# A change to a kernel

A Trainium2 kernel in raw Bass. Each change is traced through the code before it is run; then its result is given, and at the end why.

## The inputs

From the reference program:

~~~python
D_MODEL = 1024
BATCH = 1
SEQ = 512
DEPTH = 1
MEM_LEN = 256
FOX_HEADS = 8
FOX_HEAD_DIM = 64
DSA_HEADS = 8
DSA_HEAD_DIM = 64
IDX_HEADS = 8
IDX_DIM = 64
MEM_HEADS = 4
MEM_HEAD_DIM = 128
BRANCH_WIDTH = 512
N_BRANCHES = 3
D_FF = 2816
ROPE_THETA = 10000.0
Q_BLOCK = 128
TOPK_MAX = 256
EPS = 1e-6
SPLIT_SIZES = (
    BRANCH_WIDTH, BRANCH_WIDTH, BRANCH_WIDTH,
    FOX_HEADS,
    BRANCH_WIDTH, DSA_HEAD_DIM, DSA_HEAD_DIM,
    IDX_HEADS * IDX_DIM, IDX_DIM, IDX_HEADS,
    BRANCH_WIDTH,
    N_BRANCHES * D_MODEL,
)
SPLIT_POINTS = tuple(int(v) for v in np.cumsum(SPLIT_SIZES)[:-1])
D_IN = int(sum(SPLIT_SIZES))
HEAD_DIM = 64
N_HEADS_A = 8
N_KV_A = 2
N_HEADS_B = 8
N_KV_B = 2
WIDTH_A = N_HEADS_A * HEAD_DIM
WIDTH_B = N_HEADS_B * HEAD_DIM
MIX_WIDTH = WIDTH_A + WIDTH_B
WINDOW = 128
GRID_W = 64
D_FF_2 = ((8 * D_MODEL + 3 * 256 - 1) // (3 * 256)) * 256
IN_COLS = (N_HEADS_A + 2 * N_KV_A + N_HEADS_B + 2 * N_KV_B) * HEAD_DIM
def setup_inputs(seed=0):
    out = dict(first_inputs(seed))
    for name, value in second_inputs(seed + 1).items():
        if name != "x":
            out[name + "_2"] = value
    return out
def setup_inputs(seed=0):
    import zlib
    import numpy as np
    out = dict(_drawn_inputs(seed))
    spreads = {}
    factors = {'ffn1_norm': 3.6,
     'mix_norm': 3.261,
     'mem_norm': 8.0,
     'fox_q_norm': 8.0,
     'fox_k_norm': 8.0,
     'dsa_q_norm': 8.0,
     'dsa_k_norm': 8.0,
     'mem_q_norm': 8.0,
     'mem_k_norm': 8.0,
     'ffn2_norm': 5.041,
     'sink_b_2': 64.0,
     'norm_mix_pre_2': 7.77,
     'q_norm_a_2': 8.0,
     'k_norm_a_2': 8.0,
     'group_norm_a_2': 8.0,
     'group_norm_b_2': 8.0,
     'norm_mix_post_2': 8.0,
     'norm_ffn_pre_2': 8.0,
     'norm_ffn_post_2': 8.0}
    for name, (base, spread) in spreads.items():
        noise = np.random.default_rng([zlib.crc32(name.encode()), seed]).standard_normal(out[name].shape)
        drawn = base * np.exp(spread * noise) if base else spread * noise
        out[name] = __import__('jax').numpy.asarray(drawn.astype(out[name].dtype))
    for name, factor in factors.items():
        out[name] = (out[name] * factor).astype(out[name].dtype)
    return out
~~~

## The kernel

This version passes the check below. Parts that the changes do not touch are left out, as marked.

~~~python
from contextlib import ExitStack
import concourse.bass as bass
from concourse import mybir
ALU = mybir.AluOpType
ACT = mybir.ActivationFunctionType
AX = mybir.AxisListType
F32 = mybir.dt.float32
F32R = mybir.dt.float32r
I32 = mybir.dt.int32
P = 128
D = 1024
S = 512
# ... lines 13 to 34 left out
G_FQ, G_FK, G_DQ, G_DK, G_MQ, G_MK, G_QA, G_KA, G_BF = range(72, 81)
N_GAIN = 82
C_ID, C_ONE, C_BLK, C_ROT, C_CAUSAL, C_UP, C_LOW, C_FREQ, C_SIGN = (
# ... lines 38 to 46 left out
U_BR = U_GATE + 24
# ... lines 48 to 59 left out
SPL = 2
def two_blocks(nc, t, out):
    ctx = ExitStack()
    with ctx:
# ... lines 64 to 86 left out
        gain = place("gain", [P, N_GAIN + 2])
# ... lines 88 to 105 left out
        ones = const[:, C_ONE:C_ONE + P]
# ... lines 107 to 165 left out
        MASKED_K = tiles("k0h", "k0l", "k1h", "k1l")
# ... lines 167 to 184 left out
        ist, _ = lay("i_", i_at, MASKED_K + (("qh", [P, 4, S]), ("ql", [P, 4, S])))
# ... lines 186 to 216 left out
        raw_x = at("raw_x", [P, 5, S], b2a)
# ... lines 218 to 223 left out
        oub_hi = at("oub_hi", [P, 4, S], u_at + 16384, F32R)
# ... lines 225 to 231 left out
        bank = [ctx.enter_context(nc.psum_tensor(f"bank{i}", [P, S], F32)) for i in range(8)]
# ... lines 233 to 236 left out
        g_sq, g_add, g_sum, g_std, g_rec, g_hi, g_lo, g_half = (
            sem("g_" + n) for n in ("sq", "add", "sum", "std", "rec", "hi", "lo", "half"))
        c_two, g_raw = sem("c_two"), sem("g_raw")
        p_raw, fin_t, fin_hi, fin_lo = sem("p_raw"), sem("fin_t"), sem("fin_hi"), sem("fin_lo")
        mem_sq, mem_add, mem_sum, mem_std, mem_rec, mem_t, mem_hi, mem_lo = (
            sem("mem_" + n) for n in ("sq", "add", "sum", "std", "rec", "t", "hi", "lo"))
        hi_done = sem("hi_done")
        split_ready, low_quarter = sem("split_ready"), sem("low_quarter")
# ... lines 245 to 249 left out
        t_sq, t_add, t_std, t_rec, t_gain = (sem("t_" + n) for n in ("sq", "add", "std", "rec", "gain"))
        h_turned, h_kept, x_pool = sem("h_turned"), sem("h_kept"), sem("x_pool")
        sq_add, sq_pair = sem("sq_add"), sem("sq_pair")
# ... lines 253 to 255 left out
        n_sq, n_acc, n_std, n_rec, n_t, n_hi, n_lo = (
            sem("n_" + n) for n in ("sq", "acc", "std", "rec", "t", "hi", "lo"))
        f_gate, f_up, f_silu, f_prod, f_hi, f_lo, f_tile, f_out = (
            sem("f_" + n) for n in ("gate", "up", "silu", "prod", "hi", "lo", "tile", "out"))
        h_sq, h_raw, h_sum, h_std, h_rec, h_out = (
            sem("h_" + n) for n in ("sq", "raw", "sum", "std", "rec", "out"))
# ... lines 262 to 290 left out
        def _(sp):
# ... lines 292 to 297 left out
            def unit(u, slot, dst, src):
                if not (isinstance(u, int) and u < RAW):
                    free = value(u - RAW + 1)
                    sp.wait_ge(split_ready, 1)
                    sp.wait_ge(split_ready, free)
# ... lines 303 to 370 left out
            for i in range(8):
                slot, ab, mp = (U_WO2 + i) % RAW, i // 4, i % 4
                sp.wait_ge(split_ready, U_WO2 + i - RAW + 1)
# ... lines 374 to 386 left out
        N_F1, N_MIX, N_F2, N_PRE, N_POST, N_FPRE = range(6)
# ... lines 388 to 390 left out
        H_MEM, H_FOX, H_DQ, H_B2 = 1, 9, 17, 21
# ... lines 392 to 397 left out
        def square_of(ni, c):
            if ni == N_FPRE:
                return mo[:, c, :] if c else bank[5][:]
            if ni == N_POST:
                return W[2 + c]
            return W[(0, 1, 4, 5, 6, 7, 8, 9)[c] if ni in (N_MIX, N_PRE) else c % 2]
        def total_of(ni):
            return W[6 if ni == N_POST else 3]
        HEAD_SQ = W[7], W[9], W[0], W[1], W[0]
        X_OF = 0, 1, 4, 0, 1
        X_OF_B = 2, 3, 4, 2, 3
        def group_sq(g):
            return sq_a[:, int(g == 0), :] if g < 4 else raw_x[:, int(g > 4), :]
# ... lines 411 to 430 left out
        def steps_of(heads):
            steps = []
            n = 0
            for h, job in enumerate(heads):
# ... lines 435 to 470 left out
        mem_heads = [{"st": st, "keys": memory, "q": (st["qh"], st["ql"]), "k": (st["kh"], st["kl"]),
# ... lines 472 to 474 left out
                     for i, st in enumerate((mst, mst2, mst, mst2))]
        fox_heads = []
        for p, st in enumerate((fst, fst2, fst, fst2)):
# ... lines 478 to 486 left out
        ROPE_ORDER = "a0", "a1", "a2", "a3", "a4", "b0", "b1", "b2", "b3", "b4"
# ... lines 488 to 499 left out
        b2_ends = [last_step(b2_steps, 2 * g + 1) for g in range(KC)]
        S_BANKS, T_BANKS, O_BANKS, DEN_BANK = (0, 1), (2, 3, 4), (6, 7), 5
        SUM_BANK = 4
        I_BANKS = 0, 1, 6
        MEM_BANKS, FOX_BANKS = ((0,), (2, 3), (6,), 7), ((0,), (2, 3), (6, 7), None)
        AUX, Q_BANK, K_BANK = 1, 4, 5
        FIN_BANKS = 2, 6
# ... lines 507 to 513 stand in the diff
            steps = [x for x, n in enumerate(n for head in FILLS for n in head) for _ in range(n)]
            return steps[k - FIRST_FILL]
        DSA_BANKS = (0,), (2, 3), (6, 7), None
        SIDE_BANKS = 4, 5, 1
        FIRST_SIDE, SIDE_START = 13, 18
        def side_of(x):
            return 2 - x % 2
        def side_step(chunk):
# ... lines 522 to 530 left out
        def _(pool):
# ... lines 532 to 537 left out
            def split(u, k, count):
                first = isinstance(u, int) and u < SPL
                loaded = value(loaded_value, count)
                used = value(used_value, u - SPL + 1)
# ... lines 542 to 545 left out
                s = k % SPL
                pool.tensor_scalar(w_hi[:, s, :], raw[:, k, :], 1.0, 1.0, ALU.mult, ALU.mult).then_inc(hi_done, 1)
                pool.wait_ge(hi_done, u + 1)
                for quarter in range(4):
                    c = slice(quarter * 2 * P, (quarter + 1) * 2 * P)
                    pool.tensor_tensor(w_lo[:, s, c], raw[:, k, c], w_hi[:, s, c].bitcast(F32),
                                       ALU.subtract).then_inc(low_quarter if quarter < 3 else split_ready, 1)
# ... lines 553 to 558 left out
            def one(u):
                split(u, u % RAW, landed(u))
            def run(a, b):
                while a < b and a % RAW:
                    one(a)
# ... lines 564 to 570 left out
                for u in range(a, b):
                    one(u)
# ... lines 573 to 586 left out
            def forget_rows():
                pool.wait_ge(a_o, A_FOX[3])
                pool.wait_ge(split_ready, U_FOX + 6)
# ... lines 590 to 593 left out
            def mem_and_fox():
                for u in range(U_MEM, U_MEM + 6):
                    one(u)
                steps = steps_of(mem_heads)
                for i in range(4):
                    u = U_MEM + 4 * (i + 1)
                    one(u + 2)
                    low_part(A_MEM, mem_heads, steps[2 * i])
                    low_part(A_MEM, mem_heads, steps[2 * i + 1])
                    for k in (3, 4, 5):
                        one(u + k)
                steps = steps_of(fox_heads)
                for p in range(4):
# ... lines 607 to 610 left out
                    one(u + 2)
                    for k in (1, 2, 3):
                        low_part(A_FOX, fox_heads, steps[8 * p + k])
                    one(u + 3)
                    for k in (4, 5, 6, 7):
                        low_part(A_FOX, fox_heads, steps[8 * p + k])
                    for k in (4, 5):
                        one(u + k)
            for u in range(RAW):
                one(u)
            run(RAW, U_PREP)
            for u in range(U_PREP, U_MEM):
                one(u)
# ... lines 624 to 630 left out
            def split_slowly(u):
                k, s = u % RAW, u % SPL
                pool.wait_ge(raw_loaded[k], landed(u))
                pool.wait_ge(unit_done, u - SPL + 1)
                pool.tensor_scalar(w_hi[:, s, :], raw[:, k, :], 1.0, 1.0, ALU.mult, ALU.mult).then_inc(hi_done, 1)
                yield
                pool.wait_ge(hi_done, u + 1)
                for quarter in range(4):
                    c = slice(quarter * 2 * P, (quarter + 1) * 2 * P)
                    pool.tensor_tensor(w_lo[:, s, c], raw[:, k, c], w_hi[:, s, c].bitcast(F32),
                                       ALU.subtract).then_inc(low_quarter if quarter < 3 else split_ready, 1)
                    yield
            def dsa_side():
                for u in (U_BR + 2, U_BR + 3):
                    one(u)
# ... lines 646 to 648 left out
                rest = iter(())
                for x, step in enumerate(dsa_steps):
# ... lines 651 to 653 left out
                    next(rest, None)
                    if x in begun:
                        for _ in rest:
                            pass
                        rest = split_slowly(U_BR + 4 + begun.index(x))
                        next(rest)
                for _ in rest:
                    pass
                one(U_BR + 9)
            for u in range(U_GATE + 6, U_BR + SPL):
                one(u)
# ... lines 665 to 668 left out
            for u in range(U_B2, U_B2 + SPL):
                one(u)
            for st in (ast, bst):
                for name in ("k0h", "k1h", "k0l", "k1l"):
                    last = pool.memset(st[name][:].bitcast(F32), 0.0)
            last.then_inc(k_empty, 1)
            for u in range(U_B2 + SPL, U_B2 + B2_AHEAD + SPL):
                one(u)
            emptied = {fill_step(KC * k + KC - 1): U_B2 + B2_AHEAD + k for k in range(10)}
            def scale_half(m):
                pool.wait_ge(g_rec, 1)
# ... lines 680 to 692 stand in the diff
                one(u)
            def add_squares(a, b):
                pool.wait_ge(n_sq, N_POST * KC + b + 1)
                first, second = square_of(N_POST, a), square_of(N_POST, b)
                pool.tensor_tensor(first, first, second, ALU.add).then_inc(sq_add, 1)
# ... lines 698 to 705 stand in the diff
                pool.tensor_tensor(hT[:, c, :], hT[:, c, :], W[4 + c % 2], ALU.add).then_inc(x_pool, 1)
            run(U_GU3 + SPL, N_UNITS)
            for b in range(POOL_ENDS):
                pool.wait_ge(t_gain, b + 1)
                pool.tensor_tensor(ended(b), ended(b), kept(b), ALU.add).then_inc(out_pool, 1)
        @block.tensor
        def _(pe):
            def weights(u, c):
                if c == 6:
                    pe.wait_ge(split_ready, u + 1)
                elif c % 2 == 0:
                    pe.wait_ge(low_quarter, 3 * u + c // 2 + 1)
            def unit_mm(u, outs, rhs_hi, rhs_lo, n=S, per=None, before=None):
                slot = per[0] if per else 0
                if not isinstance(u, int):
                    pe.wait_ge(split_ready, u + 1)
# ... lines 722 to 741 left out
            def sum_total(ni, b):
                pe.wait_ge(n_acc, ni * KC + KC - 1)
                pe.matmul(bank[b][:], ones, total_of(ni), start=True, stop=True).then_inc(n_acc, 1)
# ... lines 745 to 757 left out
            def mem_mean():
                pe.wait_ge(m_ready, 4)
                pe.wait_ge(mem_add, 4)
                pe.matmul(bank[4][:, 0:MEM], ones, m_mean, start=True, stop=True).then_inc(mem_sum, 1)
# ... lines 762 to 768 left out
            def two_panels(u, slots, banks, ni):
                def chunk(k, c):
                    b, slot = bank[banks[k]], slots[k]
# ... lines 772 to 793 left out
            def ffn(fi, u0, ni):
# ... lines 795 to 831 left out
                def down(j, slot, start, stop):
                    pe.wait_ge(split_ready, d0 + j + 1)
# ... lines 834 to 848 left out
                pe.wait_ge(split_ready, d0 + FT - 1)
# ... lines 850 to 856 left out
                for x, (m, k) in enumerate(order):
                    if (m, k) == (0, 1):
                        pe.wait_ge(split_ready, d0 + FT)
# ... lines 860 to 865 left out
            def head_sum(i, b, sq, m, n=S):
                pe.wait_ge(h_sq, i + 1)
                pe.matmul(bank[b][:, 0:n], m, sq[:, 0:n], start=True, stop=True).then_inc(h_sum, 1)
# ... lines 869 to 992 left out
            def prep():
# ... lines 994 to 1020 left out
                for c in chunks(U_DV, 4, *early):
                    if c == 3:
                        pe.wait_ge(h_std, H_DK + 1)
# ... lines 1024 to 1031 left out
            def turn_key(j):
                pe.wait_ge(a_max, A_MEM[0] + (j + 2) * TT)
                if j == 1:
                    pe.wait_ge(h_out, H_DK + 1)
                rotate(0, (ik, dk)[j][:])
            def mem_panels(i):
# ... lines 1038 to 1058 left out
                for c in chunks(u + 2, Q_BANK, m_hi, m_lo, MEM):
                    if c == 4:
                        pe.wait_ge(h_std, h + 1)
# ... lines 1062 to 1064 left out
                for c in chunks(u + 3, K_BANK, *U):
                    if c == 6:
                        pe.wait_ge(h_std, h + 2)
                        values(VR_MEM + i, AUX, W[1], MT)
                    yield
            def fox_panels(p):
# ... lines 1071 to 1085 left out
                for c in chunks(u + 2, Q_BANK, *U):
                    if c == 2:
                        pe.wait_ge(h_std, h + 1)
# ... lines 1089 to 1091 left out
                for c in chunks(u + 3, K_BANK, *U):
                    if c == 3:
                        pe.wait_ge(h_std, h + 2)
# ... lines 1095 to 1186 left out
            def later_gates():
                for n in range(4, 24):
# ... lines 1189 to 1192 left out
                    for c in chunks(U_GATE + n, 2 + n % 4, *U):
# ... lines 1194 to 1197 left out
                        if n == 23 and c == 1:
                            pe.wait_ge(h_std, H_DQ + 4)
                            pe.wait_ge(p_raw, 5)
                            turn_values(6, dvT)
                        if n in DQ_TURNS and c == 4:
                            j = DQ_TURNS.index(n)
                            pe.wait_ge(h_out, H_DQ + j + 1)
# ... lines 1205 to 1207 left out
            def branch_mm(x, c, o):
# ... lines 1209 to 1211 left out
                if c < 3:
                    pe.wait_ge(low_quarter, 3 * u + c + 1)
                else:
                    pe.wait_ge(split_ready, u + 1)
# ... lines 1216 to 1262 left out
            def dsa_branch():
                pe.wait_ge(a_max, A_B2[0])
                pe.wait_ge(b_add, 8)
                banks = 0, 1, 4, 5, 2, 3, 6, 7
# ... lines 1267 to 1289 left out
            def out_mm(b, slot, m, c, hi):
                j, o = c % 4, bank[b][:]
                a = j * 2 * P + m % 2 * P
                pe.matmul(o, w_hi[:, slot, a:a + P], hi[:, j, :], start=j == 0, stop=False)
                pe.matmul(o, w_hi[:, slot, a:a + P], ou_lo[:, c, :], start=False, stop=False)
                return pe.matmul(o, w_lo[:, slot, a:a + P], hi[:, j, :], start=False, stop=j == 3)
            def fillers():
                def bank_free(name):
                    if name == "qa3":
                        pe.wait_ge(r_raw, RR_B2 + 1)
                    elif name == "qb0":
                        pe.wait_ge(qa_raw, 4)
                    elif name == "qb1":
                        pe.wait_ge(qa_raw, 5)
                    elif name == "qb3":
# ... lines 1305 to 1312 left out
                for m, c in A_HALF:
                    yield
                    u = U_WO2 + m // 2
                    if c == 0:
                        pe.wait_ge(split_ready, u + 1)
# ... lines 1318 to 1321 left out
                    pe.wait_ge(g_lo, c + 1)
                    last = out_mm(Q_BANK + m % 2, u % SPL, m, c, oua_hi)
                    if c == 3:
                        last.then_inc(unit_done if m % 2 else g_half, 1)
            def turn_a(a, b=AUX):
                pe.wait_ge(h_out, H_B2 + a + 1)
                rotate(b, raw_x[:, X_OF[a], :])
            def turn_b(j):
                pe.wait_ge(r_raw, RR_B2 + j + 1)
                rotate(AUX, raw_x[:, X_OF_B[j], :])
            def sum_a(a, b):
                head_sum(H_B2 + a, b, HEAD_SQ[a], blk64)
            def mixer_in():
# ... lines 1335 to 1340 left out
                for c in b2_panel("qa0"):
                    pass
# ... lines 1343 to 1347 left out
                for c in b2_panel("qa1"):
                    if c == 2:
                        sum_a(0, 6)
                    if c == 5:
                        pe.wait_ge(h_std, H_B2 + 1)
                        sum_a(1, 6)
                pe.wait_ge(v_raw, VR_B2 + 1)
                for c in b2_panel("kb"):
# ... lines 1356 to 1358 left out
                    if c == 4:
                        turn_a(0, 7)
                    if c == 6:
                        pe.wait_ge(h_std, H_B2 + 2)
                        sum_a(2, 6)
                pe.wait_ge(qa_raw, 3)
                for c in b2_panel("qa2"):
                    if c == 6:
                        pe.wait_ge(r_out, rope_no("a0") + 1)
                        turn_a(1, 7)
                fill = fillers()
                next(fill)
                scores, scores_t, values_mm = attention(A_B2, b2_heads, B2_BANKS)
                go_on(fill, 3)
                for qt in range(TT):
                    scores(0, qt)
                    go_on(fill, 1)
                    if qt == 0:
                        pe.wait_ge(h_std, H_B2 + 3)
                        sum_a(3, 6)
                def values_b():
                    pe.wait_ge(r_out, rope_no("b1") + 1)
                    values(VR_B2 + 1, AUX, W[1])
                def group_sum_a():
                    pe.wait_ge(r_out, rope_no("b3") + 1)
                    pe.wait_ge(g_add, 3)
                    pe.matmul(bank[AUX][:], ones, sq_a[:, 1, :], start=True, stop=True).then_inc(g_sum, 1)
                def aux_free(name, step):
                    pe.wait_ge(r_out, rope_no(name) + 1)
# ... lines 1388 to 1395 stand in the diff
                    28: values_b,
                    32: lambda: (pe.wait_ge(s_lo, s_no("vb") + 1), turn_b(2)),
                    41: lambda: aux_free("b2", lambda: turn_b(3)),
                    46: group_sum_a,
                    52: lambda: (pe.wait_ge(g_std, 1), turn_b(4)),
                }
                for x, (h, i, kb, t, b) in enumerate(b2_steps):
# ... lines 1403 to 1406 left out
                    go_on(fill, min(1, FILLS[h][i]))
# ... lines 1408 to 1412 left out
                    go_on(fill, FILLS[h][i] - 1)
                    if more:
                        scores(h + 1, 2 * i - 1)
                for h, i, kb, t, b in b2_steps[-PV_LAG:]:
                    if kb is not None:
                        values_mm(h, i, kb, b)
                for _ in fill:
                    pass
            mixer_in()
# ... lines 1422 to 1435 stand in the diff
                    if m == 1:
                        pe.wait_ge(a_o, A_B2[3] + 16)
                        pe.wait_ge(g_add, 6)
                        pe.matmul(bank[6][:], ones, raw_x[:, 0, :], start=True, stop=True).then_inc(g_sum, 1)
                for m in range(4, KC):
                    v = u + m // 2
                    if m >= 6:
                        pe.wait_ge(res, KC + m - 5)
                    for c in range(4, 8):
                        if c < 7:
                            pe.wait_ge(low_quarter, 3 * v + c - 3)
                        else:
# ... lines 1448 to 1461 stand in the diff
            ffn(2, U_GU3, N_FPRE)
        @block.scalar
        def _(act):
            def copy(out_, in_, s, **kw):
                act.activation(out_, in_, ACT.Copy, **kw).then_inc(s, 1)
            def load_root():
                act.activation(root_one[:, 0:1], ones[:, 0:1], ACT.Sqrt)
# ... lines 1469 to 1472 left out
            def square_in(ni, c, src):
                if c >= 2 and ni not in (N_MIX, N_PRE, N_POST, N_FPRE):
                    act.wait_ge(n_acc, ni * KC + max(1, c - 2))
                act.activation(square_of(ni, c), src[:, c, :], ACT.Square).then_inc(n_sq, 1)
            def gained_hi(ni, g0, ready, b=SUM_BANK, eager=True, hi=u_hi):
                def square(c):
                    square_in(ni, c, hT)
                for c in range(KC):
                    ready(c)
                    act.activation(hi[:, c, :], hT[:, c, :], ACT.Identity, scale=gain[:, g0 + c:g0 + c + 1]).then_inc(n_hi, 1)
# ... lines 1483 to 1494 left out
            def third_high():
                for c in range(KC):
# ... lines 1497 to 1500 left out
                    act.activation(u_hi[:, c, :], hT[:, c, :], ACT.Identity,
                                   scale=gain[:, G_FPRE2 + c:G_FPRE2 + c + 1]).then_inc(n_hi, 1)
# ... lines 1503 to 1542 left out
            def head_square(i, u, b, sq, rw, n=S):
                act.wait_ge(unit_done, u + 1)
                act.activation(sq[:, 0:n], bank[b][:, 0:n], ACT.Square).then_inc(h_sq, 1)
                copy(rw[:, 0:n], bank[b][:, 0:n], h_raw)
            def head_std(i, b, sq, width, n=S):
                act.wait_ge(h_sum, i + 1)
                act.activation(sq[:, 0:n], bank[b][:, 0:n], ACT.Sqrt, scale=1.0 / width, bias=EPS).then_inc(h_std, 1)
# ... lines 1550 to 1555 left out
            def attention(done, heads, put, banks=USUAL):
                s0, t0, b0, h0, g0 = done
                s_banks, t_banks, o_banks, den_bank = banks
# ... lines 1559 to 1653 left out
            def prep():
# ... lines 1655 to 1662 left out
                act.wait_ge(h_out, H_K0 + 1)
# ... lines 1664 to 1673 left out
                act.wait_ge(h_out, H_Q0 + 1)
# ... lines 1675 to 1691 left out
            def mem_tasks(i):
# ... lines 1693 to 1703 left out
                def q_high():
                    act.wait_ge(h_out, h + 1)
# ... lines 1706 to 1709 left out
                def k_high():
                    act.wait_ge(h_out, h + 2)
# ... lines 1712 to 1718 left out
            def fox_tasks(p):
# ... lines 1720 to 1730 left out
                def q_high():
                    act.wait_ge(h_out, h + 1)
# ... lines 1733 to 1736 left out
                def k_high():
                    act.wait_ge(h_out, h + 2)
# ... lines 1739 to 1754 left out
            def load_exp():
                act.activation(root_one[:, 0:1], ones[:, 0:1], ACT.Exp)
# ... lines 1757 to 1838 left out
            def later_gates():
                for n in range(4, 24):
# ... lines 1841 to 1848 left out
                    if n in DQ_SUMS:
                        j = DQ_SUMS.index(n)
                        act.wait_ge(a_out, A_DSA[4])
                        if j:
                            act.wait_ge(h_out, H_DQ + j)
# ... lines 1854 to 1899 left out
            def mixer_in():
                def square_a(a):
# ... lines 1902 to 1904 left out
                    if a == 4:
                        act.wait_ge(h_out, H_B2 + 3)
                    act.activation(HEAD_SQ[a], raw_x[:, X_OF[a], :], ACT.Square).then_inc(h_sq, 1)
                def std_a(a, b):
                    head_std(H_B2 + a, b, HEAD_SQ[a], HD)
                def copy_b(j):
# ... lines 1911 to 1913 left out
                    raw_copy(U_B2 + B2_PANELS.index(name), B2_BANK[name], raw_x[:, X_OF_B[j], :])
                def high_a(a):
                    act.wait_ge(r_out, rope_no(f"a{a}") + 1)
                    if a == 0:
                        halves_high((ast["k0h"], ast["k1h"]), raw_x[:, 0, :], s_hi)
                    else:
                        copy(qa2[a - 1][0][:], raw_x[:, X_OF[a], :], s_hi)
                def high_b(j):
                    act.wait_ge(r_out, rope_no(f"b{j}") + 1)
                    if j == 0:
                        halves_high((bst["k0h"], bst["k1h"]), raw_x[:, X_OF_B[0], :], s_hi)
                    else:
                        copy(qb2[j - 1][0][:], raw_x[:, X_OF_B[j], :], s_hi, scale=HD ** -0.5)
                square_a(0)
                square_a(1)
                std_a(0, 6)
                std_a(1, 6)
# ... lines 1931 to 1933 left out
                high_a(0)
                std_a(2, 6)
                copy_b(0)
                high_a(1)
                square_a(3)
                std_a(3, 6)
                load_exp()
                act.wait_ge(ld_sink, 16)
                def group_high(g):
                    act.wait_ge(a_out, A_B2[4] + g + 1)
                    act.activation(oua_hi[:, g, :] if g < 4 else oub_hi[:, g - 4, :], o2T[:, g, :], ACT.Identity,
                                   scale=gain[:, G_GN + g:G_GN + g + 1]).then_inc(g_hi, 1)
# ... lines 1946 to 1949 left out
                def group_std(b, dst_):
                    k = 1 if b == AUX else 2
# ... lines 1952 to 1954 left out
                    if m % 2:
                        act.wait_ge(unit_done, U_WO2 + m // 2 + 1)
                    else:
                        act.wait_ge(g_half, m // 2 + 1)
                    copy(mo[:, m, :], bank[Q_BANK + m % 2][:], g_part)
                first = {13: 0, 21: 1, 29: 2, 37: 3, 47: 4, 57: 5, 67: 6}
                later = {
# ... lines 1962 to 1969 stand in the diff
                    26: lambda: (copy_b(3), high_b(1)),
                    29: lambda: value_high(VT_B2 + 1, AUX, bst),
                    33: lambda: copy_b(4),
                    34: lambda: high_b(2),
                    40: lambda: (half_out(0), half_out(1)),
                    44: lambda: high_b(3),
                    45: lambda: half_out(2),
                    46: lambda: (group_std(AUX, W[0]), load_exp()),
# ... lines 1978 to 1999 left out
            for m in range(KC):
                act.wait_ge(res, KC + m + 1)
                square_in(N_POST, m, mo)
            act.wait_ge(n_acc, N_POST * KC + KC)
# ... lines 2004 to 2025 left out
        def _(dve):
            def norm_recip(std_no, n=S, groups=1):
                for g in range(groups):
                    dve.wait_ge(n_std, std_no + g + 1)
                    dve.reciprocal(W[2 + g][:, 0:n], W[2 + g][:, 0:n]).then_inc(n_rec, 1)
            def gained_low(ni, g0, c, hi=u_hi, lo=u_lo):
                dve.wait_ge(n_hi, SPLITS[ni] * KC + c + 1)
                dve.scalar_tensor_tensor(out=lo[:, c, :], in0=hT[:, c, :], scalar=gain[:, g0 + c:g0 + c + 1],
                                         in1=hi[:, c, :].bitcast(F32), op0=ALU.mult, op1=ALU.subtract).then_inc(n_lo, 1)
            def add_square(ni, c):
# ... lines 2036 to 2041 left out
                dve.tensor_tensor(total, square_of(ni, 0) if c == 1 else total, square_of(ni, c), ALU.add).then_inc(n_acc, 1)
            def mem_adds():
                for k, (a, b) in enumerate(((0, 1), (2, 3), (0, 2))):
# ... lines 2045 to 2050 left out
            def mem_scaled():
                dve.wait_ge(mem_std, 1)
                dve.reciprocal(m_root, m_root).then_inc(mem_rec, 1)
                dve.wait_ge(mem_rec, 1)
                for c in range(KC):
                    dve.scalar_tensor_tensor(out=mT[:, c, :], in0=mT[:, c, :], scalar=gain[:, G_MEM + c:G_MEM + c + 1],
                                             in1=m_root, op0=ALU.mult, op1=ALU.mult).then_inc(mem_t, 1)
            def ffn(fi, u0, ni, std_no, finish, between=None):
                norm_recip(std_no)
                dve.wait_ge(n_rec, std_no + 1)
                def two(it, first):
                    for k in range(2):
# ... lines 2063 to 2067 left out
                        dve.tensor_tensor(W[k], bank[2 * k][:], W[2], ALU.mult).then_inc(f_gate, 1)
                        dve.wait_ge(unit_done, u + 2)
                        dve.tensor_tensor(W[4 + k], bank[2 * k + 1][:], W[2], ALU.mult).then_inc(f_up, 1)
                        dve.wait_ge(f_up, fi * FT + f + 1)
                        dve.wait_ge(f_silu, fi * FT + f + 1)
                        dve.tensor_tensor(W[8 + k], W[6 + k], W[4 + k], ALU.mult).then_inc(f_prod, 1)
# ... lines 2074 to 2095 left out
            def half_residual(m):
                dve.scalar_tensor_tensor(out=hT[:, m, :], in0=bank[m][:], scalar=0.5, in1=hT[:, m, :],
                                         op0=ALU.mult, op1=ALU.add).then_inc(f_out, 1)
            def head_norm(i, sq, rw, g, n=S):
                dve.wait_ge(h_std, i + 1)
                dve.reciprocal(sq[:, 0:n], sq[:, 0:n]).then_inc(h_rec, 1)
                dve.wait_ge(h_rec, i + 1)
                dve.scalar_tensor_tensor(out=rw[:, 0:n], in0=rw[:, 0:n], scalar=gain[:, g:g + 1], in1=sq[:, 0:n],
                                         op0=ALU.mult, op1=ALU.mult).then_inc(h_out, 1)
            def rope_parts(j, src, b, cos, sin, tmp, dst_):
                def by_cos():
                    if src is dst_:
                        dve.wait_ge(r_rot, j + 1)
                    dve.tensor_tensor(dst_, src, cos, ALU.mult).then_inc(r_cos, 1)
                def by_sin():
# ... lines 2111 to 2113 left out
                    dve.tensor_tensor(tmp, bank[b][:], sin, ALU.mult).then_inc(r_sin, 1)
# ... lines 2115 to 2125 left out
            def attention(done, heads, put, banks=USUAL):
# ... lines 2127 to 2136 left out
                def diagonal(h):
                    dve.wait_ge(a_max, s0 + TT * (h + 1))
                    neg = rowmax
                    if h in sunk:
                        neg = negmax
                        k = heads[h]["sink"]
                        dve.tensor_scalar(negmax[:, h % 2, :], rowmax[:, h % 2, :], sink[:, k:k + 1], -1.0, ALU.max,
                                          ALU.mult).then_inc(a_neg, 1)
                        dve.wait_ge(a_neg, sunk.index(h) + 1)
                    dve.tensor_tensor(shift[:, h % 2, :].rearrange("p (i n) -> p i n", i=TT),
                                      ident.unsqueeze(1).to_broadcast([P, TT, P]),
                                      neg[:, h % 2, :].unsqueeze(2).to_broadcast([P, TT, P]), ALU.mult).then_inc(a_shift, 1)
                def output(g):
# ... lines 2150 to 2158 left out
                    dve.reciprocal(inverse, den).then_inc(a_rec, 1)
                    dve.wait_ge(a_rec, g0 + g + 1)
                    o = put(slice(0, P), g)
                    dve.tensor_tensor(o, o, inverse, ALU.mult).then_inc(a_out, 1)
# ... lines 2163 to 2213 left out
            dve.tensor_copy(gain[:, 0:N_GAIN], bank[1][:, 0:N_GAIN]).then_inc(const_r, 1)
# ... lines 2215 to 2271 left out
            def fin(c):
                if c >= 2:
                    dve.wait_ge(fin_lo, c - 1)
                dve.scalar_tensor_tensor(out=bank[FIN_BANKS[c % 2]][:], in0=hT[:, c, :], scalar=gain[:, G_MIX + c:G_MIX + c + 1],
                                         in1=W[2], op0=ALU.mult, op1=ALU.mult).then_inc(fin_t, 1)
# ... lines 2277 to 2279 left out
            def prep_raw(u, dst_, b, r=P):
                dve.wait_ge(unit_done, u + 1)
                dve.tensor_tensor(dst_, bank[b][0:r, :], W[2][0:r], ALU.mult).then_inc(p_raw, 1)
# ... lines 2283 to 2306 left out
            def forget_first():
                dve.memset(fg_one[:], 1.0).then_inc(fg, 1)
                dve.tensor_scalar(fg_z[:], fg_raw[0:HEADS], gain[0:HEADS, G_BF:G_BF + 1], None, ALU.add).then_inc(fg, 1)
# ... lines 2310 to 2312 left out
            def forget_sums():
# ... lines 2314 to 2317 left out
                dve.tensor_tensor_scan(fg_e[:], fg_one[:], fg_z[:], 0.0, ALU.mult, ALU.add).then_inc(fg, 1)
# ... lines 2319 to 2335 left out
            def turn_first(p):
                dve.wait_ge(h_out, H_FOX + 2 * p)
                dve.wait_ge(r_rot, R_IQ + p + 1)
                dve.tensor_tensor(W[2], bank[AUX][:], sin1[:], ALU.mult).then_inc(r_sin, 1)
            def fox_tasks(p):
                h, s, st = H_FOX + 2 * p, S_FOX + 3 * p, (fst, fst2)[p % 2]
                q = iq[:, p, :]
                dve.tensor_tensor(q, q, cos1[:], ALU.mult).then_inc(r_cos, 1)
# ... lines 2344 to 2419 left out
            def index_pair(i, first):
                for k in range(6):
# ... lines 2422 to 2425 left out
                    if first and e == 0:
                        dve.tensor_scalar(sc, W[k % 3][:, 0:n], weight, None, ALU.mult).then_inc(ix_acc, 1)
                    else:
                        dve.wait_ge(ix_acc, 6 * i + k - 2)
                        dve.scalar_tensor_tensor(out=sc, in0=W[k % 3][:, 0:n], scalar=weight, in1=sc,
                                                 op0=ALU.mult, op1=ALU.add).then_inc(ix_acc, 1)
# ... lines 2432 to 2452 left out
            with dve.Fori(0, 4) as i:
# ... lines 2454 to 2457 left out
                dve.wait_ge(h_out, H_DQ + i + 1)
                rope(R_DQ + i, q, 7, cos1[:], sin1[:], W[5], q)
            for qt in range(1, TT):
                if qt == 3:
                    dve.wait_ge(v_t, VT_DSA + 1)
                dve.tensor_scalar(topmask[qt][:, 0:(qt + 1) * P], score[:, qt, 0:(qt + 1) * P], TAKEN / 2, NEG,
                                  ALU.is_gt, ALU.mult).then_inc(tk_mask, 1)
            def side_gate(x):
# ... lines 2466 to 2473 left out
                dve.tensor_tensor(o[:] if n else gated, o[:], gated, ALU.mult).then_inc(b_mul, 1)
# ... lines 2475 to 2550 left out
            def mixer_in():
# ... lines 2552 to 2554 left out
                def raw_a_of(a):
# ... lines 2556 to 2559 left out
                    dve.tensor_tensor(raw_x[:, X_OF[a], :], bank[B2_BANK[name]][:], r_all, ALU.mult).then_inc(qa_raw, 1)
                def raw_v_of(e):
                    name = ("va", "vb")[e]
                    dve.wait_ge(unit_done, U_B2 + B2_PANELS.index(name) + 1)
                    dve.tensor_tensor(W[e], bank[B2_BANK[name]][:], r_all, ALU.mult).then_inc(v_raw, 1)
                def norm_a(a):
                    head_norm(H_B2 + a, HEAD_SQ[a], raw_x[:, X_OF[a], :], G_KA if a == 0 else G_QA)
                def turn_a(a, b=AUX):
                    x = raw_x[:, X_OF[a], :]
                    by_cos, by_sin, both = rope_parts(rope_no(f"a{a}"), x, b, tab2[:, 2, :], tab2[:, 3, :],
                                                      turn_tmp[:], x)
                    return lambda: (dve.wait_ge(h_out, H_B2 + a + 1), by_cos()), by_sin, both
                def turn_b(j):
                    x = raw_x[:, X_OF_B[j], :]
                    return rope_parts(rope_no(f"b{j}"), x, AUX, tab2[:, 0, :], tab2[:, 1, :], turn_tmp[:], x)
# ... lines 2575 to 2577 left out
                def low_a(a):
                    x = raw_x[:, X_OF[a], :]
                    if a == 0:
                        halves_low(s_no("ka"), (ast["k0l"], ast["k1l"]), x, (ast["k0h"], ast["k1h"]))
                    else:
                        low(s_no(f"qa{a - 1}"), qa2[a - 1][1][:], x, qa2[a - 1][0][:])
                def low_b(j):
                    x = raw_x[:, X_OF_B[j], :]
# ... lines 2586 to 2590 left out
                    dve.scalar_tensor_tensor(out=lo[:], in0=x, scalar=float(HD ** -0.5), in1=hi[:].bitcast(F32),
                                             op0=ALU.mult, op1=ALU.subtract).then_inc(s_lo, 1)
                def scale_table(k):
                    dve.tensor_tensor(tab2[:, k, :], tab2[:, k, :], r_all, ALU.mult).then_inc(tab_scaled, 1)
# ... lines 2595 to 2598 left out
                norm_a(0)
# ... lines 2600 to 2602 left out
                turned(turn_a(0, 7))
                norm_a(1)
                low_a(0)
                turned(turn_a(1, 7))
                low_a(1)
                raw_a_of(3)
                def group_low(g):
                    dve.wait_ge(g_hi, g + 1)
                    dve.wait_ge(g_sq, g + 1)
                    hi = oua_hi[:, g, :] if g < 4 else oub_hi[:, g - 4, :]
                    dve.scalar_tensor_tensor(out=ou_lo[:, g, :], in0=o2T[:, g, :], scalar=gain[:, G_GN + g:G_GN + g + 1],
                                             in1=hi.bitcast(F32), op0=ALU.mult, op1=ALU.subtract).then_inc(g_lo, 1)
                    add_group(g)
                def add_group(g):
                    k = g % 4
                    if k:
                        if k > 1:
                            dve.wait_ge(g_add, 3 * (g // 4) + k - 1)
                        total = group_sq(g - k)
                        dve.tensor_tensor(total, total, group_sq(g), ALU.add).then_inc(g_add, 1)
                def factor(k):
# ... lines 2624 to 2641 stand in the diff
                    (14, "end"): lambda: norm_a(4),
                    (17, "mid"): a4[0],
                    (17, "end"): a4[1],
                    (18, "mid"): a4[2],
                    (18, "end"): lambda: low_a(4),
                    (21, "mid"): lambda: group_low(1),
                    (22, "mid"): lambda: raw_v_of(1),
                    (22, "end"): lambda: (dve.wait_ge(tab_scaled, 2), turned(b0)),
                    (24, "end"): lambda: low_b(0),
                    (25, "mid"): b1[0],
                    (25, "end"): b1[1],
                    (26, "mid"): b1[2],
                    (26, "end"): lambda: low_b(1),
                    (29, "mid"): lambda: group_low(2),
                    (30, "end"): lambda: value_low(s_no("vb"), bst, AUX),
                    (33, "mid"): b2[0],
# ... lines 2658 to 2664 stand in the diff
                    (45, "end"): lambda: low_b(3),
                    (48, "mid"): lambda: group_low(4),
                    (49, "end"): lambda: factor(0),
                    (53, "mid"): b4[0],
                    (53, "end"): b4[1],
                    (54, "mid"): b4[2],
                    (55, "end"): lambda: low_b(4),
                    (58, "mid"): lambda: group_low(5),
                    (68, "start"): lambda: group_low(6),
                }
                def task(x, place):
                    if (x, place) in tasks:
                        tasks[x, place]()
# ... lines 2678 to 2683 stand in the diff
                    task(x, "start")
                    if h + 1 < len(b2_heads) and i in (1, 2):
                        maxes(h + 1, 2 * i - 2)
                        task(x, "mid")
                        maxes(h + 1, 2 * i - 1)
                    if h + 1 < len(b2_heads) and i == 2:
                        diagonal(h + 1)
                    if x - PV_LAG - 2 in b2_ends:
                        output(b2_ends.index(x - PV_LAG - 2))
                    task(x, "end")
                group_low(KC - 1)
                factor(1)
            mixer_in()
            def join(m):
# ... lines 2698 to 2702 left out
                dve.tensor_tensor(bank[b][:], bank[b][:], W[1], ALU.mult).then_inc(o_part, 1)
# ... lines 2704 to 2706 left out
            for m in range(KC):
                join(m)
                if m == 6:
                    dve.wait_ge(n_sq, N_POST * KC + 6)
                    dve.tensor_tensor(square_of(N_POST, 4), square_of(N_POST, 4), square_of(N_POST, 5), ALU.add).then_inc(sq_pair, 1)
            dve.wait_ge(n_std, N_POST + 1)
            dve.reciprocal(bank[6][:], bank[6][:]).then_inc(n_rec, 1)
            dve.wait_ge(n_rec, N_POST + 1)
            def gained(c, dst_):
                dve.scalar_tensor_tensor(out=dst_, in0=mo[:, c, :], scalar=gain[:, G_POST2 + c:G_POST2 + c + 1],
                                         in1=bank[6][:], op0=ALU.mult, op1=ALU.mult).then_inc(n_t, 1)
            def third_square(c):
# ... lines 2719 to 2721 left out
                dve.tensor_tensor(bank[5][:] if c < KC - 1 else total_of(N_FPRE), bank[5][:], square_of(N_FPRE, c), ALU.add).then_inc(n_acc, 1)
            for c in range(2):
                b = bank[7 - 3 * c]
                gained(c, b[:])
                dve.wait_ge(n_t, SCALED[N_POST] * KC + c + 1)
# ... lines 2727 to 2738 left out
            def token_part(i):
                dve.wait_ge(t_sq, 2 * i + 1)
                dve.tensor_scalar(f_part[:, i:i + 1], f_sums[:, 2 * i:2 * i + 1], 1.0 / D, EPS,
                                  ALU.mult, ALU.add).then_inc(t_add, 1)
            def token_rows(i):
                dve.wait_ge(t_std, i + 1)
                dve.reciprocal(f_root[:, i:i + 1], f_root[:, i:i + 1]).then_inc(t_rec, 1)
                dve.wait_ge(t_rec, i + 1)
                for b in (2 * i, 2 * i + 1):
                    dve.scalar_tensor_tensor(out=out_tok[:, i, half_of(b)], in0=bank[b][:], scalar=f_root[:, i:i + 1],
                                             in1=gain_row[:, half_of(b)], op0=ALU.mult, op1=ALU.mult).then_inc(t_gain, 1)
# ... lines 2750 to 2804 left out
~~~

## The check

Each version is built for the chip and then run in the instruction-level simulator with its race detector on. The run must end, and the outputs must be finite and agree with the reference within bounds. A version can fail by a data race, a semaphore race, a deadlock, NaN or inf, wrong values, a read of memory that it has not written, or a refusal by the build. The simulator fills memory that was never written with NaN and refuses most reads of bytes that still belong to an earlier tile.

## Change 1, to the kernel above

~~~diff
--- before.py
+++ after.py
@@ -507,7 +507,7 @@
         USUAL = S_BANKS, T_BANKS, O_BANKS, DEN_BANK
         B2_BANKS = (0,), (2, 3), (6, 7), None
         FIRST_FILL = 7
-        FILLS = [(1, 2, 2, 0)] * 8 + [(1, 2, 2, 0, 0), (1, 1, 2, 0, 0)] + [(1, 2, 1, 0, 0)] * 6
+        FILLS = [(1, 2, 2, 0)] * 8 + [(1, 2, 2, 0, 0), (1, 1, 0, 2, 0)] + [(1, 2, 1, 0, 0)] * 6
         A_HALF = [(m, c) for m in range(2) for c in range(3)] + [(0, 3), (1, 3)]
         A_HALF += [(m, c) for m in range(2, KC) for c in range(4)]
         def fill_step(k):
@@ -680,13 +680,20 @@
                 pool.wait_ge(g_part, m + 1)
                 pool.tensor_tensor(mo[:, m, :], mo[:, m, :], W[0], ALU.mult).then_inc(half_scaled, 1)
             scaled = {55: 0, 57: 1, 58: 2, 60: 3, 62: 4, 65: 5, 68: 6}
+            rest = iter(())
             for x, step in enumerate(b2_steps):
                 if step[2] is not None:
                     low_part(A_B2, b2_heads, step)
+                next(rest, None)
                 if x in emptied and emptied[x] + SPL < U_WO2 + 4 + SPL - 1:
-                    one(emptied[x] + SPL)
+                    for _ in rest:
+                        pass
+                    rest = split_slowly(emptied[x] + SPL)
+                    next(rest)
                 if x in scaled:
                     scale_half(scaled[x])
+            for _ in rest:
+                pass
             one(U_WO2 + 4 + SPL - 1)
             scale_half(KC - 1)
             for u in range(U_WO2 + 4 + SPL, U_GU3):
@@ -698,8 +705,6 @@
             add_squares(0, 1)
             one(U_GU3)
             add_squares(2, 3)
-            pool.wait_ge(sq_add, 2)
-            add_squares(0, 2)
             one(U_GU3 + 1)
             for c in range(2, KC):
                 pool.wait_ge(n_t, SCALED[N_POST] * KC + c + 1)
@@ -1388,8 +1393,8 @@
                     step()
                 hooks = {
                     2: lambda: (pe.wait_ge(h_std, H_B2 + 4), turn_a(2)),
-                    9: lambda: aux_free("a2", lambda: turn_a(3)),
-                    11: lambda: aux_free("a3", lambda: sum_a(4, AUX)),
+                    10: lambda: aux_free("a2", lambda: turn_a(3)),
+                    13: lambda: aux_free("a3", lambda: sum_a(4, AUX)),
                     17: lambda: (pe.wait_ge(h_std, H_B2 + 5), turn_a(4)),
                     20: lambda: aux_free("a4", lambda: turn_b(0)),
                     25: lambda: aux_free("b0", lambda: turn_b(1)),
@@ -1422,14 +1427,18 @@
             def w_out_b():
                 banks = 4, 5, 0, 1, 2, 3, 4, 5
                 u = U_WO2 + 4
-                pe.wait_ge(split_ready, u + 2)
+                pe.wait_ge(split_ready, u + 1)
                 pe.wait_ge(g_part, KC)
                 pe.wait_ge(a_max, A_B2[0] + 16 * TT)
                 pe.wait_ge(r_out, rope_no("b4") + 1)
-                for c in range(4, 7):
-                    pe.wait_ge(g_lo, c + 1)
-                    for m in range(4):
-                        out_mm(banks[m], (u + m // 2) % SPL, m, c, oub_hi)
+                for pair_of in range(2):
+                    for c in range(4, 7):
+                        pe.wait_ge(g_lo, c + 1)
+                        if pair_of:
+                            pe.wait_ge(low_quarter, 3 * (u + 1) + c - 3)
+                        for m in (2 * pair_of, 2 * pair_of + 1):
+                            out_mm(banks[m], (u + pair_of) % SPL, m, c, oub_hi)
+                pe.wait_ge(split_ready, u + 2)
                 pe.wait_ge(g_lo, 8)
                 for m in range(4):
                     out_mm(banks[m], (u + m // 2) % SPL, m, 7, oub_hi).then_inc(unit_done if m % 2 else g_half, 1)
@@ -1448,14 +1457,14 @@
                             pe.wait_ge(split_ready, v + 1)
                         last = out_mm(banks[m], v % SPL, m, c, oub_hi)
                     last.then_inc(unit_done if m % 2 else g_half, 1)
-                for k, c in enumerate((4, 0, 6, 7)):
-                    if c == 4:
+                for k, c in enumerate((0, 2, 4, 6, 7)):
+                    if c < 4:
+                        pe.wait_ge(sq_add, c // 2 + 1)
+                    elif c == 4:
                         pe.wait_ge(sq_pair, 1)
-                    elif c == 0:
-                        pe.wait_ge(sq_add, 3)
                     else:
                         pe.wait_ge(n_sq, N_POST * KC + c + 1)
-                    last = pe.matmul(bank[7][:], ones, square_of(N_POST, c), start=k == 0, stop=k == 3)
+                    last = pe.matmul(bank[7][:], ones, square_of(N_POST, c), start=k == 0, stop=k == 4)
                 last.then_inc(n_acc, KC)
             w_out_b()
             pe.wait_ge(n_std, N_POST + 1)
@@ -1962,8 +1971,8 @@
                     3: lambda: high_a(2),
                     4: lambda: square_a(4),
                     7: lambda: copy_b(1),
-                    10: lambda: high_a(3),
-                    11: lambda: (std_a(4, AUX), load_exp()),
+                    12: lambda: high_a(3),
+                    14: lambda: (std_a(4, AUX), load_exp()),
                     13: lambda: copy_b(2),
                     18: lambda: high_a(4),
                     23: lambda: high_b(0),
@@ -2624,18 +2633,28 @@
                     dve.wait_ge(g_std, k + 1)
                     dve.reciprocal(W[k], W[k]).then_inc(g_rec, 1)
                     dve.wait_ge(g_rec, k + 1)
+                def norm_one(a):
+                    sq = HEAD_SQ[a]
+                    dve.wait_ge(h_std, H_B2 + a + 1)
+                    dve.reciprocal(sq[:, 0:S // 2], sq[:, 0:S // 2])
+                def norm_two(a):
+                    sq, rw, g = HEAD_SQ[a], raw_x[:, X_OF[a], :], G_QA
+                    dve.reciprocal(sq[:, S // 2:S], sq[:, S // 2:S]).then_inc(h_rec, 1)
+                    dve.wait_ge(h_rec, H_B2 + a + 1)
+                    dve.scalar_tensor_tensor(out=rw, in0=rw, scalar=gain[:, g:g + 1], in1=sq,
+                                             op0=ALU.mult, op1=ALU.mult).then_inc(h_out, 1)
                 a2, a3, a4 = turn_a(2), turn_a(3), turn_a(4)
                 b0, b1, b2, b3, b4 = (turn_b(j) for j in range(5))
                 tasks = {
-                    (0, "end"): lambda: norm_a(2),
+                    (0, "end"): lambda: norm_two(2),
                     (1, "mid"): lambda: value_ones(bst),
                     (2, "end"): lambda: (turned(a2), raw_a_of(4)),
                     (3, "end"): lambda: low_a(2),
                     (6, "end"): lambda: norm_a(3),
-                    (9, "mid"): a3[0],
-                    (9, "end"): a3[1],
-                    (10, "mid"): a3[2],
-                    (10, "end"): lambda: low_a(3),
+                    (10, "mid"): a3[0],
+                    (10, "end"): a3[1],
+                    (11, "end"): a3[2],
+                    (12, "end"): lambda: low_a(3),
                     (13, "mid"): lambda: group_low(0),
                     (13, "end"): lambda: scale_table(0),
                     (14, "mid"): lambda: scale_table(1),
@@ -2658,7 +2677,7 @@
                     (33, "end"): b2[1],
                     (34, "mid"): b2[2],
                     (34, "end"): lambda: low_b(2),
-                    (38, "start"): lambda: group_low(3),
+                    (38, "end"): lambda: group_low(3),
                     (43, "mid"): b3[0],
                     (43, "end"): b3[1],
                     (44, "mid"): b3[2],
@@ -2678,6 +2697,8 @@
                 maxes, diagonal, output = attention(A_B2, b2_heads, lambda r, g: o2T[r, g, :], B2_BANKS)
                 for qt in range(TT):
                     maxes(0, qt)
+                    if qt == 0:
+                        norm_one(2)
                 diagonal(0)
                 for x in range(len(b2_steps) + PV_LAG + 3):
                     h, i = b2_steps[x][:2] if x < len(b2_steps) else (len(b2_heads), 0)
~~~

### Trace

1. Hunks in order.
 - `FILLS`: head 9 goes from (1,1,2,0,0) to (1,1,0,2,0), which moves PE fillers and `emptied`.
 - Pool: the `one(...)` in the b2 loop becomes `split_slowly` (w_hi, w_lo, raw, hi_done, low_quarter, split_ready).
 - Pool: `add_squares(0, 2)` and its `sq_add` wait go.
 - PE hooks 9 and 11 move to 10 and 13 (bank 1).
 - `w_out_b`: c 4..6 run by pairs of m with finer waits (banks 4, 5, 0, 1).
 - Square sums: five matmuls into bank 7.
 - ACT: `high_a(3)` 10→12, `std_a(4)` 11→14.
 - DVE: `norm_a(2)` is cut into `norm_one`/`norm_two` on W[0]; the a3 rope and `low_a(3)` move later; `group_low(3)` goes from 38 start to 38 end.

2. FILLS arithmetic. Heads 0–7 give 5 entries each (40), head 8 gives 5, head 9 gives 4 and heads 10–15 give 4 each, 73 in all before and after. Steps number 32+40=72. Head 9 covers x=37..41; its entries move from 37,38,39,39 to 37,38,40,40. `go_on(fill, FILLS[h][i] - 1)` receives -1 for a zero, as other zero entries already give. The `emptied` keys, `fill_step(8k+7)`, have list indices 0,8,...,72: x = 0,6,13,18,25,32,40,49,59,69. They are distinct; only 39→40 changed.

3. Do the moved fillers meet a cycle? List indices 47 and 48 are k=54 and 55. If A_HALF starts at k=48 (80 fillers less 32), these are (0,3) and (1,3). Both need `g_lo` 4 from `group_low(3)`, now at DVE (38,"end"). That needs `g_hi` 4 and `g_sq` 4 from ACT's step 37, which needs earlier DVE work. PE at x=38 needs (1,2), that is `g_lo` 3, from DVE (29,"mid"). PE therefore reaches x=40 needing nothing of DVE later than the first maximum of x=39, which DVE takes after `group_low(3)` from scores that PE has already issued.

4. ACT step 40 runs `half_out(0), half_out(1)`, needing `g_half` 1 and `unit_done` U_WO2+1, which PE now issues within x=40 rather than x=39. Can PE's second filler at x=40 need ACT's later work? x=40 is i=3, so no next-head scores stand between the two `go_on` calls. Values lag by PV_LAG, so they need ACT and Pool steps before 40. Transposes are held back at most by earlier exps, on what is printed. ACT 13 `copy_b(2)` likewise depends on a unit ending at PE x=13. The lines 1403–1412 are left out; nothing printed makes a cycle.

5. Pool's `split_slowly`. The first `next` gives hi; the next four x give the quarters. Gaps between starts are at least 5 (13→18), and `for _ in rest: pass` drains any remainder, so units keep their order and `hi_done >= u + 1`, three low_quarter and one split_ready per unit still hold. The waits are `raw_loaded[k]` at `landed(u)` and `unit_done` at u-SPL+1. The first trip is x=0, unit U_B2+8 if B2_AHEAD is 6, after unit +6 ends at PE x=0.
 Need dates: begun x=0, ready x=4, first used x=6; begun 6, ready 10, used 13; 13/17/20; 18/22/26; 25/29/33; 32/36/42; 40/44/49; 49/53/59; 59/63, used in `w_out_b`. Every split is finished by a Pool step earlier than the PE step that uses it, and Pool at x depends on softmax step x, the loads and earlier units and, in `scale_half`, on `g_rec` and `g_part` from earlier steps. The last, k=9, is excluded by the strict `<` and served by `one(U_WO2 + 4 + SPL - 1)`. `scale_half` at 60 and 62 interleaves but touches only `mo` and W[0].

6. Squares. `add_squares(0,1)` leaves W[2]=sq0+sq1 with sq_add 1; `add_squares(2,3)` leaves W[4]=sq2+sq3 with sq_add 2. PE sums c = 0, 2, 4, 6, 7, waiting 1, 2, `sq_pair`, n_sq; start at k=0, stop at k=4. All eight squares are counted once. Could a later writer of W[4] or W[5] overtake the reads? Pool's read of W[5] precedes sq_add 2, PE waits for that, `n_acc` by KC follows the last matmul, and `gained` comes after `n_std`. That closes it.

7. `w_out_b`: u=U_WO2+4. The first pair needs `split_ready` u+1 and covers m=0,1 from slot u%SPL. The second pair at c=4 waits low_quarter 3(u+1)+1, then +2 and +3. `out_mm` reads columns j*2P..(j+1)*2P with j=c%4, exactly quarter j; w_hi of that unit precedes its quarters through `hi_done`. For c=7, `split_ready` u+2 covers the last quarter. `start` at j=0 opens each bank, and the four banks are separate, so one group's start clears no other's bits. The bank-free waits (`g_part`, `a_max`, `r_out`) remain before all of it. Unit u+1 needs only unit_done of U_WO2+3, issued earlier by PE. Sound.

8. DVE `norm_one(2)`: it waits `h_std` H_B2+3, met already because `low_a(1)` needs `high_a(1)`, which ACT issues after `std_a(2, 6)`. It rewrites W[0] columns 0:256 without an increment. Is the later read of that half ordered? `norm_two` issues the second reciprocal with `.then_inc(h_rec, 1)` and waits H_B2+3 before the full-width read. The Trainium skill's PSUM page calls the VectorE queue strict FIFO, and its VectorE page says a next op starts only once the pipe is empty, with one intervening op removing the stale read; here maxes, diagonal and the second reciprocal intervene. The increment of the second thus covers the first. h_rec and h_out are each incremented once, so counts hold. W[0] is next written by `square_a(4)`, which waits `h_out` H_B2+3.

9. The a3 chain: DVE (6,"end") `norm_a(3)`; PE hook 10 waits r_out a2 and h_out; DVE (10,"mid") cos waits r_rot; (10,"end") sin; (11,"end") sum. x=10 has i=2, so "mid" runs. ACT 12 waits r_out a3, then DVE (12,"end") `low_a(3)`. Head 4's scores are issued at PE x=13, after that. No s_hi or r_out of another name falls between, so counts keep their order.

10. PE hook 13 waits r_out a3, then writes bank 1 from W[0]; ACT 14 `std_a(4)` waits h_sum, then DVE (14,"end") `norm_a(4)` and PE hook 17 waits h_std H_B2+5. ACT 13's `copy_b(2)` needs PE x=13's filler, behind the hook, whose r_out came at DVE 11. Bank 1 has no other printed user from 10 to 17. ACT keys 12 and 14 duplicate no key. No cycle.

11. Weighing: every moved wait points to an earlier step of its producer, or to the same step where the producer does not wait for it in turn. The riskiest new access is the full read of W[0] in `norm_two`, closed by `dve.wait_ge(h_rec, H_B2 + a + 1)` behind in-order execution. The tightest timing is ACT 40 against PE 40, which shows no cycle on the printed lines. The forecast is a pass.

Verdict before the run: it passes the check (chance of passing: 80 in 100).

### Result

The version passed the check. It also gave the right result on a Trainium2 chip.

## Why change 1 passed

A near version deadlocked:

~~~text
DeadlockException: Deadlock detected!
simulate(): machine quiescent with 35 timeline(s) still parked — deadlock:
  core 0 I-11178: parked on SemWait { wait: SyncWait { sync_type: semaphore, id: 199, ant_name: Some("a_t"), wait_mode: sem_ge_imm, wait_value: Some(113), wait_reg: None }, receive_overhead_ns: 4 }
  core 0 I-13203: parked on SemWait { wait: SyncWait { sync_type: semaphore, id: 195, ant_name: Some("a_s"), wait_mode: sem_ge_imm, wait_value: Some(123), wait_reg: None }, receive_overhead_ns: 7 }
[cut]
~~~

From that version to this one:

~~~diff
--- before.py
+++ after.py
@@ -508,5 +508,5 @@
         B2_BANKS = (0,), (2, 3), (6, 7), None
         FIRST_FILL = 7
-        FILLS = [(1, 2, 2, 0)] * 8 + [(1, 2, 2, 0, 0), (1, 1, 2, 0, 0)] + [(1, 2, 1, 0, 0)] * 6
+        FILLS = [(1, 2, 2, 0)] * 8 + [(1, 2, 2, 0, 0), (1, 1, 0, 2, 0)] + [(1, 2, 1, 0, 0)] * 6
         A_HALF = [(m, c) for m in range(2) for c in range(3)] + [(0, 3), (1, 3)]
         A_HALF += [(m, c) for m in range(2, KC) for c in range(4)]
@@ -2678,5 +2678,5 @@
                     (34, "mid"): b2[2],
                     (34, "end"): lambda: low_b(2),
-                    (39, "end"): lambda: group_low(3),
+                    (38, "end"): lambda: group_low(3),
                     (43, "mid"): b3[0],
                     (43, "end"): b3[1],
~~~

The place most likely to break is the pair of fillers `(0, 3)` and `(1, 3)`. Each runs `pe.wait_ge(g_lo, c + 1)` with c = 3, so PE needs `g_lo` at 4, which `group_low(3)` raises. They are list indices 47 and 48, which `(1, 1, 0, 2, 0)` places at x = 40.

`(38, "end"): lambda: group_low(3)` comes after the maxima of x = 38 only, and PE can issue those scores because its filler there is `(1, 2)`, needing `g_lo` 3. DVE therefore raises 4 without anything from PE beyond x = 38.

In the near version `(1, 1, 2, 0, 0)` put both fillers at x = 39, and `group_low(3)` stood at `(39, "end")`. Step 39 has i = 2, so DVE first runs `maxes(h + 1, 2 * i - 2)`. PE issues the matching `scores(h + 1, 2 * i - 2)` only after `go_on(fill, min(1, FILLS[h][i]))`, which there runs the filler `(0, 3)`. PE waited for DVE's `g_lo` and DVE for PE's scores.

The parked wait on `a_s` 123 is DVE's, for `scores(10, 2)`; the one on `a_t` 113 is likely that stall spreading to ACT's step 40; the lines shown do not name PE's half. The rule is from the code: a wait must not need an increment that its own queue's later work enables. The original kernel had `(38, "start")`. Either differing line alone was not run.

The trace in hindsight. The forecast was right. Step 3 decided it: it placed the fillers at x = 40 and `group_low(3)` at DVE 38, with PE 38 needing only `g_lo` 3.

Step 5 is false in "40/44/49" and "49/53/59": first uses are list indices 57 and 65, so x = 52 and x = 62. Both lie later, so the splits are still ready in time.

Step 8's "a next op starts only once the pipe is empty" is false: the Trainium skill's VectorE page says an op that is not held starts earlier.

Step 4 rested on left-out lines 1403–1406 and 1408–1412 (it counts line 1407, the first `go_on`, as left out, but that line is printed), and step 5 on a guessed `B2_AHEAD` of 6. The pass settles the doubts about step 40 and the split reciprocal for this run.

To carry over. When fillers or the tasks that feed them are moved between steps, list what the feeding engine must finish earlier in its own step, and check that the waiting engine issues none of it after its wait.
